# A change to a kernel

A Trainium2 kernel in raw Bass. Each change is traced through the code before it is run; then its result is given, and at the end why.

## The inputs

From the reference program:

~~~python
D_MODEL = 1024
BATCH = 1
SEQ = 1024
DEPTH = 2
ROPE_THETA = 10000.0
NORM_EPS = 1e-6
Q_BLOCK = 128
DIFF_HEADS = 4
DIFF_HEAD_DIM = 64
DIFF_QK_WIDTH = DIFF_HEADS * 2 * DIFF_HEAD_DIM
DIFF_WIDTH = DIFF_HEADS * 2 * DIFF_HEAD_DIM
DIFF_SUBLN_EPS = 1e-5
MLA_HEADS = 4
MLA_NOPE_DIM = 64
MLA_ROPE_DIM = 32
MLA_V_DIM = 64
MLA_Q_RANK = 256
MLA_KV_RANK = 128
MLA_WIDTH = MLA_HEADS * MLA_V_DIM
RET_HEADS = 4
RET_QK_DIM = 64
RET_V_DIM = 64
RET_CHUNK = 128
RET_QK_WIDTH = RET_HEADS * RET_QK_DIM
RET_WIDTH = RET_HEADS * RET_V_DIM
RET_GN_EPS = 1e-6
MIX_WIDTH = DIFF_WIDTH + MLA_WIDTH + RET_WIDTH
IN_SIZES = (DIFF_QK_WIDTH, DIFF_QK_WIDTH, DIFF_WIDTH,
            MLA_Q_RANK, MLA_KV_RANK, MLA_ROPE_DIM,
            RET_QK_WIDTH, RET_QK_WIDTH, RET_WIDTH, RET_WIDTH)
IN_COLS = sum(IN_SIZES)
FFN_HIDDEN = -(-8 * D_MODEL // (3 * 256)) * 256
kernel_name = "hybrid_diff_mla_retention_block"
_drawn_inputs = setup_inputs
def setup_inputs(seed: int = 0) -> dict:
    key = jax.random.key(seed)
    ks = jax.random.split(key, 24)
    f32 = jnp.float32
    L = DEPTH
    def dense(k, shape, fan_in):
        return jax.random.normal(k, shape, f32) * (fan_in ** -0.5)
    def gain(k, shape):
        return 1.0 + 0.01 * jax.random.normal(k, shape, f32)
    x = jax.random.normal(ks[0], (BATCH, SEQ, D_MODEL), f32)
    positions = (jnp.arange(SEQ, dtype=jnp.int32)[None, :]
                 + jax.random.randint(ks[1], (BATCH, 1), 0, 1024, dtype=jnp.int32))
    return {
        "x": x,
        "positions": positions,
        "attn_norm": gain(ks[2], (L, D_MODEL)),
        "w_in": dense(ks[3], (L, D_MODEL, IN_COLS), D_MODEL),
        "diff_lam_q1": 0.1 * jax.random.normal(ks[4], (L, DIFF_HEAD_DIM), f32),
        "diff_lam_k1": 0.1 * jax.random.normal(ks[5], (L, DIFF_HEAD_DIM), f32),
        "diff_lam_q2": 0.1 * jax.random.normal(ks[6], (L, DIFF_HEAD_DIM), f32),
        "diff_lam_k2": 0.1 * jax.random.normal(ks[7], (L, DIFF_HEAD_DIM), f32),
        "diff_subln": gain(ks[8], (L, 2 * DIFF_HEAD_DIM)),
        "mla_q_norm": gain(ks[9], (L, MLA_Q_RANK)),
        "mla_w_uq": dense(ks[10], (L, MLA_Q_RANK, MLA_HEADS * (MLA_NOPE_DIM + MLA_ROPE_DIM)), MLA_Q_RANK),
        "mla_kv_norm": gain(ks[11], (L, MLA_KV_RANK)),
        "mla_w_ukv": dense(ks[12], (L, MLA_KV_RANK, MLA_HEADS * (MLA_NOPE_DIM + MLA_V_DIM)), MLA_KV_RANK),
        "ret_gn_w": gain(ks[13], (L, RET_WIDTH)),
        "ret_gn_b": 0.01 * jax.random.normal(ks[14], (L, RET_WIDTH), f32),
        "w_out": dense(ks[15], (L, MIX_WIDTH, D_MODEL), MIX_WIDTH),
        "ffn_norm": gain(ks[16], (L, D_MODEL)),
        "w_gate": dense(ks[17], (L, D_MODEL, FFN_HIDDEN), D_MODEL),
        "w_up": dense(ks[18], (L, D_MODEL, FFN_HIDDEN), D_MODEL),
        "w_down": dense(ks[19], (L, FFN_HIDDEN, D_MODEL), FFN_HIDDEN),
        "final_norm": gain(ks[20], (D_MODEL,)),
    }
def setup_inputs(seed=0):
    import zlib
    import numpy as np
    out = dict(_drawn_inputs(seed))
    spreads = {}
    factors = {'attn_norm': 3.706,
     'diff_subln': 7.842,
     'mla_q_norm': 8.0,
     'mla_kv_norm': 8.0,
     'ret_gn_w': 8.0,
     'ret_gn_b': 8.0,
     'ffn_norm': 6.233,
     'final_norm': 5.914}
    for name, (base, spread) in spreads.items():
        noise = np.random.default_rng([zlib.crc32(name.encode()), seed]).standard_normal(out[name].shape)
        drawn = base * np.exp(spread * noise) if base else spread * noise
        out[name] = jnp.asarray(drawn.astype(out[name].dtype))
    for name, factor in factors.items():
        out[name] = (out[name] * factor).astype(out[name].dtype)
    return out
~~~

## The kernel

This version passes the check below. Parts that the changes do not touch are left out, as marked.

~~~python
import math
from contextlib import ExitStack
import numpy as np
import concourse.bass as bass
from concourse import mybir
F32 = mybir.dt.float32
F32R = mybir.dt.float32r
I32 = mybir.dt.int32
ALU = mybir.AluOpType
ACT = mybir.ActivationFunctionType
AX_X = mybir.AxisListType.X
P = 128
DEPTH = 2
SEQ = 1024
D = 1024
T = SEQ // P
KD = D // P
DESC = range(T - 1, -1, -1)
DIFF_HEADS, DIFF_DIM = 4, 64
MLA_HEADS, NOPE, ROPE, MLA_V = 4, 64, 32, 64
MLA_QK = NOPE + ROPE
# ... lines 22 to 26 left out
PAIRS = HALF // P
KH = KD // 2
DIFF_W = DIFF_HEADS * 2 * DIFF_DIM
RET_W = RET_HEADS * RET_DIM
COL_DQ, COL_DK, COL_DV = 0, DIFF_W, 2 * DIFF_W
# ... lines 32 to 40 left out
CH_DIFF, CH_MLA, CH_UKV, CH_RET, CH_OUT, CHUNKS = 0, 4, 5, 6, 8, 10
# ... lines 42 to 47 left out
NORM2_RINGS = 2 * KD + 2
RING = 2 * KD + 4 * (T + PT_RINGS) + (T + 4 * (2 * T + PT_RINGS)) + 2 * T + 2 * KD + NORM2_RINGS
# ... lines 50 to 72 stand in the diff
    for a in range(MLA_HEADS * T + 3):
        if 0 <= a - 1 < MLA_HEADS * T:
            ring += groups_of_four(T - 1 - (a - 1) % T)
        if 0 <= a - 3 < MLA_HEADS * T:
            ring += 1
            back[a - 3] = ring
        if a + T < MLA_HEADS * T:
            ring += 1
# ... lines 81 to 87 stand in the diff
    s_exp=2 * DIFF_HEADS * T + MLA_HEADS * T,
    inv_sum=ATT_UNITS, lam_ratio=DIFF_HEADS * T, p_ready=DIFF_HEADS * T, pv_done=ATT_UNITS, o_free=ATT_UNITS,
# ... lines 90 to 92 left out
    m_qrope=T, m_cn=T,
# ... lines 94 to 106 left out
SUM_CREDIT, STEP_CREDIT, X_CREDIT = 1, 1, T
# ... lines 108 to 112 left out
DN_STEPS = 7 * PAIRS
# ... lines 114 to 142 left out
def hybrid_block_kernel(nc, x, positions, attn_norm, w_in, diff_lam_q1, diff_lam_k1, diff_lam_q2, diff_lam_k2,
# ... lines 144 to 153 left out
    HT, WSLOT, XREG, EREG, MREG, CREG = 0, 64 * KB, 128 * KB, 160 * KB, 176 * KB, 200 * KB
    def sb(name, shape, dt, at):
        return nc.alloc_sbuf_tensor_at(name, shape, dt, offset=base + at)
# ... lines 157 to 163 left out
    w_diff = [weight(f"w_diff{i}", [P, KD, 3 * P], slots[i]) for i in range(2)]
# ... lines 165 to 197 left out
    m_q = sb("m_q", [P, T, MLA_HEADS, MLA_QK], F32, MREG)
    m_k = sb("m_k", [P, T, MLA_HEADS, MLA_QK], F32, MREG + 12 * KB)
    m_z = sb("m_z", [P, T, MLA_COLS], F32, slots[1] + 16 * KB)
    ct_hi = [sb(f"ct_hi{i}", [P, 3, P], F32R, slots[1] + (12, 29)[i] * KB) for i in range(2)]
# ... lines 202 to 209 stand in the diff
    gn_b = sb("gn_b", [P, RET_W], F32, HT + 63 * KB)
    rt_hi = [sb(f"rt_hi{i}", [P, 2, P], F32R, HT + (56 + i) * KB) for i in range(3)]
    rt_lo = [sb(f"rt_lo{i}", [P, 2, P], F32R, HT + (59 + i) * KB) for i in range(3)]
    rk_hi = [sb(f"rk_hi{i}", [P, P], F32R, EREG + 10 * KB + 512 * i) for i in range(2)]
    rk_lo = [sb(f"rk_lo{i}", [P, P], F32R, EREG + 11 * KB + 512 * i) for i in range(2)]
# ... lines 215 to 283 left out
    cos_m = keep("cos_m", [P, T, 16])
    sin_m = keep("sin_m", [P, T, 2, 16])
# ... lines 286 to 331 left out
    with ctx:
        ctx.enter_context(nc.allow_non_contiguous_dma(reason="columns of gains and positions, a few KB"))
        banks = ctx.enter_context(nc.psum_tensor("banks", [P, 8, 512], F32))
        S = {name: ctx.enter_context(nc.semaphore(name)) for name in PER}
# ... lines 336 to 347 left out
        def tile_of(unit):
            return T - 1 - unit % T
        DIFF_UNITS = DIFF_HEADS * T
# ... lines 351 to 369 left out
        def _(sp):
# ... lines 371 to 380 left out
            for L in range(DEPTH):
                def arrives(dst, src, name):
                    sp.dma_start(dst, src).then_inc(S[name], 16)
# ... lines 384 to 389 left out
                def load_columns(chunk, w, starts, width):
                    src = w_in[L].rearrange("(k p) n -> p k n", p=P)
                    for i, start in enumerate(starts):
                        arrives(w[:, :, i * width:(i + 1) * width], src[:, :, start:start + width],
                                f"w_in{slot(chunk)}")
                def load_diff(h):
                    load_columns(h, w_diff[h % 2][2], [c + h * P for c in (COL_DQ, COL_DK, COL_DV)], P)
                def load_ret(p):
                    load_columns(CH_RET + p, w_ret[2], [COL_RET + i * RET_W + p * P for i in range(4)], P)
# ... lines 399 to 406 stand in the diff
                    sp.wait_ge(S["x_done"], L * PER["x_done"] + done)
                    arrives(x_dram.rearrange("(t p) d -> p t d", p=P)[:, tiles, :], X[:, tiles, :], f"x_saved{half}")
# ... lines 409 to 523 left out
                for i in range(A_RING, DN_STEPS):
# ... lines 525 to 528 left out
                    load_a(i)
                    if i in rest:
# ... lines 531 to 536 stand in the diff
            sp.wait_ge(S["gu"], DEPTH * PER["gu"])
            sp.wait_ge(S["a_out"], DEPTH * PER["a_out"])
            sp.dma_start(final_gain[:], final_norm.partition_broadcast(P)).then_inc(S["final_in"], 16)
            for i, t in enumerate(NORM_TILES):
# ... lines 541 to 548 left out
        def _(pe):
# ... lines 550 to 560 left out
            def first_half(layer):
                pe.wait_ge(S["n_xn"], layer * PER["n_xn"] + T // 2)
# ... lines 563 to 569 left out
            for L in range(DEPTH):
                ring, freed = [KD], [0]
                def ring_empty():
                    if ring[0] > freed[0]:
                        pe.wait_ge(S["tr_free"], L * PER["tr_free"] + ring[0])
                    freed[0] = ring[0]
# ... lines 576 to 588 left out
                def project(u, t, chunk, w, n, parts=(0, 1)):
                    if 0 in parts:
                        pe.wait_ge(S["w_hi"], L * PER["w_hi"] + PARTS * (chunk + 1))
# ... lines 592 to 598 stand in the diff
                            pe.wait_ge(S["z_free"], L * PER["z_free"] + u - 1)
                    bank = banks[:, z_bank(u), 0:n]
                    for part in parts:
                        pairs = [pair for k in range(part * KD // 2, (part + 1) * KD // 2) for pair in
                                 split((ht_hi[:, k, tokens(t)], ht_lo[:, k, tokens(t)]), (w[0][:, k, :], w[1][:, k, :]))]
                        mm = products(bank, pairs, first=part == 0, last=part == 1)
# ... lines 605 to 613 stand in the diff
                        tr.then_inc(S["tr_done"], 1)
                def diff_project(u, part):
                    if 0 <= u < DIFF_UNITS:
                        project(u, tile_of(u), u // T, w_diff[u // T % 2], 3 * P, (part,))
# ... lines 618 to 678 left out
                def mla_up(u):
                    pe.wait_ge(S["w_hi"], L * PER["w_hi"] + CH_UKV + 1)
                    pe.wait_ge(S["w_lo"], L * PER["w_lo"] + CH_UKV)
# ... lines 682 to 690 left out
                    products(banks[:, 2 * (u % 2), 0:MLA_HEADS * MLA_QK], pairs)
                    products(banks[:, 2 * (u % 2) + 1, :], split((hi[:, 2, :], lo[:, 2, :]), (w_ukv[0][:], w_ukv[1][:])))\
                        .then_inc(S["u_done"], 1)
                for a in DIFF_STEPS:
# ... lines 695 to 700 stand in the diff
                    if a == DIFF_UNITS:
# ... lines 702 to 711 stand in the diff
                        pe.wait_ge(S["z_free"], L * PER["z_free"] + min(DIFF_UNITS, a + T - 1))
# ... lines 713 to 715 left out
                def mla_transpose(u):
                    h, t = u // T, tile_of(u)
                    if h == 0:
                        pe.wait_ge(S["m_qrope"], L * PER["m_qrope"] + u + 1)
# ... lines 720 to 983 left out
        def _(act):
# ... lines 985 to 990 left out
            act.activation(cos_m[:], cosarg[:, :, 32:48], ACT.Sin).then_inc(S["tab_act"], 1)
# ... lines 992 to 999 left out
            def high_first(layer):
                act.wait_ge(S["params_in"], layer * PER["params_in"] + PER["params_in"])
# ... lines 1002 to 1005 left out
            def weights_first(layer):
                act.wait_ge(S["w_in0"], layer * PER["w_in0"] + 16 * 3)
                for i in range(PARTS):
                    k = slice(i * KD // PARTS, (i + 1) * KD // PARTS)
                    act.activation(w_diff[0][0][:, k, :], w_diff[0][2][:, k, :], ACT.Copy).then_inc(S["w_hi"], 1)
# ... lines 1011 to 1014 left out
            for L in range(DEPTH):
                ring = [KD]
                def round_ring():
                    ring[0] += 1
                    act.wait_ge(S["tr_done"], L * PER["tr_done"] + ring[0])
                    return ring[0] - 1
                def round_weights(chunk, n_in, parts, whole=PARTS):
                    act.wait_ge(S[f"w_in{slot(chunk)}"], L * PER[f"w_in{slot(chunk)}"] + n_in)
                    for hi, raw in parts:
                        act.activation(hi, raw, ACT.Copy).then_inc(S["w_hi"], PARTS // whole)
                def square_rows(norm, i, t, ready, n):
                    act.wait_ge(S[ready], L * PER[ready] + n)
                    if norm * T + i:
                        act.wait_ge(S["n_sq"], L * PER["n_sq"] + norm * T + i)
# ... lines 1029 to 1035 left out
                def weights(chunk, parts=range(PARTS)):
# ... lines 1037 to 1040 left out
                    elif chunk == CH_UKV:
                        act.wait_ge(S["w_gain"], L * PER["w_gain"] + 1)
# ... lines 1043 to 1047 left out
                    step = KD // PARTS
                    round_weights(chunk, 16 * n, [(w[0][:, i * step:(i + 1) * step, :], w[2][:, i * step:(i + 1) * step, :])
                                                  for i in parts])
# ... lines 1051 to 1058 stand in the diff
                def diff_v(u):
                    if Z_MLA <= u < Z_MLA + T:
# ... lines 1061 to 1112 left out
                def mla_up(u):
# ... lines 1114 to 1120 left out
                    act.activation(m_v[:, t, :, 0, :], kvb[:, :, NOPE:], ACT.Copy).then_inc(S["m_vhi"], 1)
                    act.activation(m_q[:, t, :, 0:NOPE], qb[:, :, 0:NOPE], ACT.Copy)
                    act.activation(m_k[:, u, :, 0:NOPE], kvb[:, :, 0:NOPE], ACT.Copy).then_inc(S["m_nope"], 1)
                act.wait_ge(S["x_saved1"], L * PER["x_saved1"] + 16)
                for a in DIFF_STEPS:
# ... lines 1126 to 1128 left out
                    if 0 <= a - 1 < DIFF_UNITS:
                        high_probs(a - 1, tile_of(a - 1))
                    if DIFF_UNITS - 1 <= a <= DIFF_UNITS:
# ... lines 1132 to 1146 stand in the diff
                    if a == DIFF_UNITS:
                        mla_up(0)
# ... lines 1149 to 1349 left out
                act.wait_ge(S["u_c"], L * PER["u_c"] + PER["u_c"])
# ... lines 1351 to 1357 stand in the diff
                        for j in range(4):
                            act.activation(d_s1[:, j, :], banks[:, j, :], ACT.Copy).then_inc(S["d_s1"], 1)
                if L + 1 < DEPTH:
# ... lines 1361 to 1363 left out
            for i, t in enumerate(NORM_TILES):
                act.wait_ge(S["x_done"], (DEPTH - 1) * PER["x_done"] + X_CREDIT + i + 1)
# ... lines 1366 to 1373 left out
        def _(dve):
            dve.sem_inc(S["x_done"], X_CREDIT)
            dve.sem_inc(S["db_sum"], SUM_CREDIT)
# ... lines 1377 to 1392 left out
            for bits in (5, 13, 30, 50):
                part = round(left * 2.0 ** bits) / 2.0 ** bits
# ... lines 1395 to 1401 left out
            def scale_first(layer, half):
                dve.wait_ge(S["n_rstd"], layer * PER["n_rstd"] + (1 if half else 2))
                for j in range(4):
                    t = 4 * half + j
                    dve.tensor_scalar((rows if half else rows1)[:, j, :], X[:, t, :], row_rstd[:, t:t + 1], None, ALU.mult)\
                        .then_inc(S["n_xn"], 1)
            def low_first(layer, blocks):
                for k in blocks:
                    dve.wait_ge(S["tr_hi"], layer * PER["tr_hi"] + k + 1)
                    at_ = tokens(4, 4)
# ... lines 1412 to 1418 stand in the diff
                w.then_inc(S["w_lo0"], 1)
            dve.wait_ge(S["params_in"], PER["params_in"])
            scale_first(0, 1)
# ... lines 1422 to 1425 left out
            for L in range(DEPTH):
                ring, high = [KD], [KD]
# ... lines 1428 to 1432 left out
                def scale_rows(tiles, roots, halves=(rows, rows1)):
                    for t in tiles:
                        dve.wait_ge(S["n_rstd"], L * PER["n_rstd"] + roots)
                        dve.tensor_scalar(halves[t // 4][:, t % 4, :], X[:, t, :], row_rstd[:, t:t + 1], None, ALU.mult)\
                            .then_inc(S["n_xn"], 1)
# ... lines 1438 to 1448 left out
                for m in range(2):
                    if m:
                        dve.wait_ge(S["lam"], L * PER["lam"] + 1)
                    dve.tensor_tensor_reduce(lam_prod[:], lam_vec[:, 2 * m, :], lam_vec[:, 2 * m + 1, :], 1.0, 0.0, ALU.mult,
                                             ALU.add, lam_sum[:, m:m + 1]).then_inc(S["lam"], 1)
                def lambdas():
                    dve.wait_ge(S["lam"], L * PER["lam"] + 3)
                    dve.tensor_tensor(neg_lam[:], lam_exp[:, 1:2], lam_exp[:, 0:1], ALU.subtract).then_inc(S["lam"], 1)
                    dve.wait_ge(S["lam"], L * PER["lam"] + 4)
# ... lines 1458 to 1465 stand in the diff
                                                 ht_hi[:, k, at_].bitcast(F32), ALU.mult, ALU.subtract).then_inc(S["tr_free"], 1)
                def rotate(z, a, b, t):
                    dve.tensor_tensor(a[:].rearrange("p v s d -> p (v s) d"), z.rearrange("p (v d) -> p v d", d=32),
                                      cos_d[:, t, :].unsqueeze(1).to_broadcast([P, 8, 32]), ALU.mult)
                    return dve.tensor_tensor(b[:], z.rearrange("p (v s d) -> p v s d", v=4, s=2)[:, :, ::-1, :],
                                             sin_d[:, t].unsqueeze(1).to_broadcast([P, 4, 2, 32]), ALU.mult)
                def diff_rotate(u):
# ... lines 1473 to 1478 left out
                    rotate(bank[:, 0:2 * P], rope_a[u % 2], rope_b[u % 2], tile_of(u)).then_inc(S["rope_ab"], 1)
# ... lines 1480 to 1521 left out
                def take_output(dst, bank, width):
                    dve.tensor_reduce(dst, bank[:, 0:2 * width].rearrange("p (c d) -> p d c", c=2), AX_X, ALU.add).then_inc(S["o_free"], 1)
# ... lines 1524 to 1527 left out
                def mla_latents(half):
                    units = slice(4 * half, 4 * half + 4)
                    tiles = slice(4 - 4 * half, T - 4 * half)
                    dve.wait_ge(S["m_rstd"], L * PER["m_rstd"] + half + 1)
                    for u in range(T)[units]:
                        dve.tensor_scalar(m_z[:, u, 0:Q_RANK], m_z[:, u, 0:Q_RANK], m_rs[:, 0, u:u + 1], None, ALU.mult)
                        dve.tensor_scalar(m_z[:, u, Q_RANK:Q_RANK + KV_RANK], m_z[:, u, Q_RANK:Q_RANK + KV_RANK], m_rs[:, 1, u:u + 1],
                                          None, ALU.mult).then_inc(S["m_cn"], 1)
                    zr = m_z[:, units, Q_RANK + KV_RANK:MLA_COLS].rearrange("p u (s d) -> p u s d", s=2)
                    dve.tensor_tensor(mk_a[:, units], zr, cos_m[:, tiles, :][:, ::-1, :].unsqueeze(2).to_broadcast([P, 4, 2, 16]), ALU.mult)
                    dve.tensor_tensor(mk_b[:, units], zr[:, :, ::-1, :], sin_m[:, tiles][:, ::-1], ALU.mult).then_inc(S["m_kab"], 1)
# ... lines 1539 to 1542 left out
                for a in DIFF_STEPS:
# ... lines 1544 to 1549 left out
                        diff_maxima(a)
                    if 0 <= a - 1 < DIFF_UNITS:
# ... lines 1552 to 1563 stand in the diff
                        diff_maxima(a)
                    if 0 <= a < DIFF_UNITS:
                        combine(a)
                    if a == DIFF_UNITS - 2:
                        mla_latents(0)
                def mla_up(u):
                    t = tile_of(u)
                    dve.wait_ge(S["m_nope"], L * PER["m_nope"] + u + 1)
# ... lines 1572 to 1581 stand in the diff
                    t = tile_of(u)
                    r = low_ring()
# ... lines 1584 to 1598 left out
                def mla_back(a):
                    if 0 <= a < MLA_UNITS:
                        ring[0] += 1
                        dve.wait_ge(S["tr_done"], L * PER["tr_done"] + ring[0])
                        dve.wait_ge(S["o_out"], L * PER["o_out"] + DIFF_UNITS + a - 1)
# ... lines 1604 to 1613 stand in the diff
                        mla_low(u - 4)
# ... lines 1615 to 1631 left out
                def ret_inner(n):
# ... lines 1633 to 1638 left out
                    dve.tensor_tensor(r_at[:].rearrange("p (j n) -> p j n", j=2), banks[:, 0:2, 0:P], causal[:].unsqueeze(1).to_broadcast([P, 2, P]), ALU.mult).then_inc(S["r_at"], 1)
# ... lines 1640 to 1650 left out
                def ret_take(n):
# ... lines 1652 to 1655 left out
                    dve.tensor_reduce(r_sum[m % 3][:, i], banks[:, RET_OUT[0]:RET_OUT[1] + 1, 0:P].rearrange("p j (c d) -> p j d c", c=2),
                                      AX_X, ALU.add).then_inc(S["r_take"], 1)
# ... lines 1658 to 1717 left out
                def gu_sums(m, g, has_before):
# ... lines 1719 to 1722 left out
                    done = L * PER["f_sum"] + g * 8 + 4 * m
# ... lines 1724 to 1789 left out
                def gate_up(g, has_before, has_next):
                    for m in range(2):
# ... lines 1792 to 1799 left out
                        dve.tensor_tensor(u2[m][:], u1[m][:], b[1], ALU.add).then_inc(S["u_s2"], 1)
# ... lines 1801 to 1806 left out
                        dve.tensor_tensor(u3[m][:], u1[m][:], b[1], ALU.add).then_inc(S["u_s3"], 1)
# ... lines 1808 to 1815 left out
                        dve.tensor_tensor(u1[m][:], u3[m][:], b[2], ALU.add).then_inc(S["u_u1"], 1)
# ... lines 1817 to 1827 left out
                        dve.tensor_tensor(u2[m][:], u2[m][:], b[2], ALU.add).then_inc(S["u_c"], 1)
                def activation_sums(g):
                    after("a_1", g, 1, 1)
                    after("a_0", g, 1, 1)
                    done = L * PER["a_sum"] + g * 4
                    dve.tensor_tensor(as3[:], a0[0][:], a1[0][:], ALU.subtract).then_inc(S["a_sum"], 1)
                    dve.tensor_tensor(a1[0][:], a1[0][:], a1[1][:], ALU.add).then_inc(S["a_sum"], 1)
                    dve.wait_ge(S["a_sum"], done + 2)
                    dve.tensor_tensor(as2[:], a1[0][:], a0[0][:], ALU.subtract).then_inc(S["a_sum"], 1)
                    dve.wait_ge(S["a_sum"], done + 3)
# ... lines 1838 to 1845 left out
                def sums_down(i):
# ... lines 1847 to 1849 left out
                    done = L * PER["db_sum"] + dn_sums(i) + SUM_CREDIT
                    if p == 6:
# ... lines 1852 to 1854 left out
                        dve.tensor_tensor(wd11[:, k, :], wd(WD12, k), wd11[:, k, :], ALU.subtract).then_inc(S["db_sum"], 1)
                        dve.wait_ge(S["db_sum"], done - 1)
                        dve.tensor_tensor(raw, wd(WD22, k), wd11[:, k, :], ALU.subtract).then_inc(S["db_sum"], 1)
                    elif p == 7:
                        dve.tensor_tensor(raw, wd(WD22, k), wd(WD12, k), ALU.subtract).then_inc(S["db_sum"], 1)
                    elif p == 4:
                        dve.tensor_tensor(raw, wd(WD22, k), wd11[:, k, :], ALU.subtract).then_inc(S["db_sum"], 1)
                        dve.wait_ge(S["db_sum"], done - 1)
                        dve.tensor_tensor(raw, raw, wd(WD21, k), ALU.subtract).then_inc(S["db_sum"], 1)
                def take_down(p):
# ... lines 1865 to 1868 left out
                    for j in range(4):
                        left, right = slice(0, 512), slice(512, D)
                        if p == 6:
                            dve.wait_ge(S["d_s1"], L * PER["d_s1"] + 4)
                            dve.tensor_tensor(d_s2[:, j, :], d_s1[:, j, :], banks[:, 4 + j, :], ALU.add).then_inc(S["d_s2"], 1)
                        elif p == 2:
                            dve.tensor_tensor(X[:, j, left], X[:, j, left], banks[:, j, :], ALU.add).then_inc(S["d_x11"], 1)
                        elif p == 7:
                            dve.tensor_tensor(d_s1[:, j, :], d_s1[:, j, :], banks[:, 4 + j, :], ALU.add).then_inc(S["d_s3"], 1)
                        elif p == 5:
                            dve.wait_ge(S["d_x2"], L * PER["d_x2"] + 8)
                            dve.tensor_tensor(X[:, 4 + j, right], X[:, 4 + j, right], banks[:, j, :], ALU.add).then_inc(S["d_x22"], 1)
# ... lines 1881 to 1883 left out
                        elif p == 3:
                            dve.wait_ge(S["d_x12"], L * PER["d_x12"] + 4)
                            dve.wait_ge(S["d_x11"], L * PER["d_x11"] + 4)
                            dve.tensor_tensor(X[:, j, right], X[:, j, right], banks[:, j, :], ALU.add).then_inc(S["x_done"], 1)
# ... lines 1888 to 1901 stand in the diff
            for i, t in enumerate(NORM_TILES):
# ... lines 1903 to 1908 left out
        def _(pool):
            pool.memset(minus_half, -0.5).then_inc(S["half_ok"], 1)
            pool.wait_ge(S["half_ok"], 1)
# ... lines 1912 to 1919 stand in the diff
                        if norm:
                            pool.wait_ge(S["n_xn"], L * PER["n_xn"] + T)
                        pool.wait_ge(S["n_sq"], L * PER["n_sq"] + squared)
                        pool.sem_inc(S["passed"], 1)
                        pool.tensor_scalar(row_ms[:, cols], row_ss[:, cols], 1.0 / D, NORM_EPS, ALU.mult, ALU.add).then_inc(S["n_ms"], 1)
                        pool.wait_ge(S["n_ms"], L * PER["n_ms"] + done + i + 1)
                        inverse_root(row_rstd[:, cols], row_ms[:, cols]).then_inc(S["n_rstd"], 1)
                def weights(chunk, parts=range(PARTS)):
                    if chunk == CH_UKV:
                        pool.wait_ge(S["w_hi"], L * PER["w_hi"] + PARTS * (chunk + 1))
                        pool.tensor_tensor(w_uq[1][:], w_uq[2][:], w_uq[0][:].bitcast(F32), ALU.subtract)
                        pool.tensor_tensor(w_ukv[1][:], w_ukv[2][:], w_ukv[0][:].bitcast(F32), ALU.subtract).then_inc(S["w_lo"], 1)
# ... lines 1932 to 1934 left out
                    step = KD // PARTS
                    for i in parts:
                        pool.wait_ge(S["w_hi"], L * PER["w_hi"] + PARTS * chunk + i + 1)
                        k = slice(i * step, (i + 1) * step)
# ... lines 1939 to 1945 stand in the diff
                    return pool.tensor_tensor(dst[:] if copies > 1 else dst[:].unsqueeze(2), a, b, ALU.add)
# ... lines 1947 to 1952 left out
                def diff_root(a):
# ... lines 1954 to 1958 left out
                    pool.tensor_scalar(o_ms[:, b], o_ss[:, b], 1.0 / (2 * DIFF_DIM), SUBLN_EPS, ALU.mult, ALU.add).then_inc(S["o_ms"], 1)
# ... lines 1960 to 1966 left out
                    pool.tensor_tensor(d_mx[a % 2][:], d_sum[a % 2][:], o_rr[:, b].to_broadcast([P, P]), ALU.mult).then_inc(S["o_rr"], 1)
                    pool.wait_ge(S["o_rr"], L * PER["o_rr"] + a + 1)
                    pool.tensor_tensor(d_mx[a % 2][:], d_mx[a % 2][:], subln[:], ALU.mult).then_inc(S["o_out"], 1)
                def mla_roots(half):
# ... lines 1971 to 1974 left out
                    pool.tensor_scalar(m_msq[:, 1, units], m_ss[:, 1, units], 1.0 / KV_RANK, NORM_EPS, ALU.mult, ALU.add).then_inc(S["m_ms"], 1)
# ... lines 1976 to 1978 left out
                def mla_k_rotation(units, kab):
                    n = units.stop - units.start
                    pool.wait_ge(S["m_kab"], L * PER["m_kab"] + kab)
                    a, b = (x[:, units].rearrange("p u s d -> p u (s d)").unsqueeze(2).to_broadcast([P, n, MLA_HEADS, ROPE]) for x in (mk_a, mk_b))
                    pool.tensor_tensor(m_k[:, units, :, NOPE:], a, b, ALU.add).then_inc(S["m_krope"], 1)
# ... lines 1984 to 1997 stand in the diff
                    if a == DIFF_UNITS - 1:
                        mla_k_rotation(slice(0, 2), 1)
                    if a < DIFF_UNITS and a // T + 2 < CH_UKV and 3 <= a % T < 3 + PARTS:
                        weights(a // T + 2, [a % T - 3])
                    elif a == (CH_UKV - 2) * T + 1:
                        pool.wait_ge(S["w_in1"], L * PER["w_in1"] + 16 * 10)
# ... lines 2004 to 2006 left out
                        pool.tensor_scalar(w_ukv[2][:], w_ukv[2][:], kv_gain[:], None, ALU.mult).then_inc(S["w_gain"], 1)
                    elif a == (CH_UKV - 2) * T + 3:
# ... lines 2009 to 2015 stand in the diff
                mla_k_rotation(slice(6, T), 2)
                for u in range(3, T):
                    mla_q_rotation(tile_of(u))
                for step in range(MLA_UNITS + 3):
# ... lines 2020 to 2026 left out
                    if step - 1 in ret_unit_at:
                        n = ret_unit_at[step - 1]
                        pool.wait_ge(S["rope_ab"], L * PER["rope_ab"] + ROPE_RET + n + 1)
                        pool.tensor_tensor(r_rot[n], r_ab[0][:].rearrange("p v s d -> p v (s d)"),
                                           r_ab[1][:].rearrange("p v s d -> p v (s d)"), ALU.add).then_inc(S["rope_sum"], 1)
# ... lines 2032 to 2044 left out
                def ret_root(m):
# ... lines 2046 to 2050 left out
                    pool.tensor_tensor(r_ms[:, b, :].rearrange("p (i j) -> p i j", i=2), mv[:, b, :, 1].rearrange("p (i j) -> p i j", i=2),
                                       xz[:, p, 2:4].unsqueeze(1).to_broadcast([P, 2, 2]), ALU.add).then_inc(S["r_ms"], 1)
                    pool.wait_ge(S["r_ms"], L * PER["r_ms"] + m + 1)
                    inverse_root(r_rs[:, b, :], r_ms[:, b, :]).then_inc(S["r_rstd"], 1)
                def ret_finish(m):
# ... lines 2056 to 2063 left out
                    pool.tensor_tensor(r_norm[b][:], r_norm[b][:], bias, ALU.add).then_inc(S["r_gb"], 1)
# ... lines 2065 to 2071 left out
                def out_low(k):
                    pool.wait_ge(S["w_hi"], L * PER["w_hi"] + PARTS * CH_OUT + k // 2 + 1)
                    for n in (slice(0, 256), slice(256, 512)):
                        st = pool.tensor_tensor(w_o[0][1][:, k, n], w_o[0][2][:, k, n], w_o[0][0][:, k, n].bitcast(F32), ALU.subtract)
                    if k == KD - 1:
                        st.then_inc(S["w_lo"], 1)
# ... lines 2078 to 2104 left out
                def add_down(p):
# ... lines 2106 to 2108 left out
                    for j in range(4):
                        pool.wait_ge(S[taken], L * PER[taken] + j + 1)
                        if p == 6:
                            pool.tensor_tensor(X[:, j, 512:D], X[:, j, 512:D], d_s2[:, j, :], ALU.add).then_inc(S["d_x12"], 1)
                        else:
                            for cols in (slice(0, 512), slice(512, D)):
                                pool.tensor_tensor(X[:, 4 + j, cols], X[:, 4 + j, cols], d_s1[:, j, :], ALU.add).then_inc(S["d_x2"], 1)
# ... lines 2116 to 2150 left out
~~~

## The check

Each version is built for the chip and then run in the instruction-level simulator with its race detector on. The run must end, and the outputs must be finite and agree with the reference within bounds. A version can fail by a data race, a semaphore race, a deadlock, NaN or inf, wrong values, a read of memory that it has not written, or a refusal by the build. The simulator fills memory that was never written with NaN and refuses most reads of bytes that still belong to an earlier tile.

## Change 1, to the kernel above

~~~diff
--- before.py
+++ after.py
@@ -50,23 +50,26 @@
 PARTS = 4
 V_SLOTS = T + 2
 def diff_transposes(a):
+    if a < 3 - T:
+        return [0, 1] if a == 2 - T else []
     return [u for u in (a + T - 1,) if 0 <= u < DIFF_HEADS * T]
 def mla_roped(u):
     return 1 if u < 2 else 2 if u < 6 else 3
 def mla_scaled(u):
     return u // 4 + 1
 DIFF_STEPS = range(-T, DIFF_HEADS * T + 2)
-SECOND_HALF = {1 - T: range(KD // 2), 2 - T: range(KD // 2, KD)}
-SQUARE_STEP, TRANSPOSE_STEP = 4, 2
+SECOND_HALF = {(2 - T, 0): (0, 1), (2 - T, 1): (2, 3), (3 - T, 0): (4, 5), (3 - T, 1): (6, 7)}
+SQUARE_STEP, TRANSPOSE_STEP, FIRST_WEIGHTS_STEP = 6, 2, 70
 def diff_rings():
     ring, after = KD, {}
     for a in DIFF_STEPS:
-        ring += len(SECOND_HALF.get(a, ()))
+        ring += len(SECOND_HALF.get((a, 0), ()))
         if 0 <= a - 1 < DIFF_HEADS * T:
             ring += groups_of_four(T - 1 - (a - 1) % T)
         for u in diff_transposes(a):
             ring += 1
             after[u] = ring
+        ring += len(SECOND_HALF.get((a, 1), ()))
     return after
 def mla_back_rings():
     ring, back = 2 * KD + DIFF_HEADS * (T + PT_RINGS) + 2 * T, {}
@@ -81,7 +84,7 @@
     return back
 PER = dict(
     params_in=16 * 8, ret_in=16 * 3, x_saved0=16, x_saved1=16, x_back0=16, x_back1=16, mix_in=16,
-    w_in0=16 * (3 + 3 + 1 + 4 + 4 + 1), w_in1=16 * (3 + 3 + 4 + 1), w_gain=1, w_hi=PARTS * CHUNKS, w_lo=CHUNKS - 1, w_lo0=1,
+    w_in0=16 * (3 + 3 + 1 + 4 + 4 + 1), w_in1=16 * (3 + 3 + 4 + 1), w_gain=1, w_hi=PARTS * CHUNKS, w_lo=CHUNKS - 1, w_lo0=2,
     lam=5, n_sq=2 * T, n_ms=5, n_rstd=5, n_xn=2 * T, tr_done=RING, tr_hi=RING - NORM2_RINGS - MLA_HEADS * T, tr_free=RING - 1,
     z_done=Z_UNITS, z_free=Z_UNITS, rope_ab=6 * T, rope_sum=6 * T, v_hi=6 * T,
     s_done=2 * DIFF_HEADS * T + MLA_HEADS * T, s_max=2 * DIFF_HEADS * T + MLA_HEADS * T,
@@ -202,8 +205,8 @@
     ct_lo = [sb(f"ct_lo{i}", [P, 3, P], F32R, slots[1] + (12, 29)[i] * KB + 1536) for i in range(2)]
     mk_a = sb("mk_a", [P, T, 2, 16], F32, EREG + 11 * KB)
     mk_b = sb("mk_b", [P, T, 2, 16], F32, EREG + 15 * KB)
-    mq_a = sb("mq_a", [P, MLA_HEADS, 2, 16], F32, EREG + 5120)
-    mq_b = sb("mq_b", [P, MLA_HEADS, 2, 16], F32, EREG + 5632)
+    mq_a = [sb(f"mq_a{i}", [P, MLA_HEADS, 2, 16], F32, EREG + 5120 + 1024 * i) for i in range(2)]
+    mq_b = [sb(f"mq_b{i}", [P, MLA_HEADS, 2, 16], F32, EREG + 5632 + 1024 * i) for i in range(2)]
     m_square = sb("m_square", [P, Q_RANK], F32, MREG + 21 * KB)
     causal = sb("causal", [P, P], F32, slots[1] + 11 * KB + 512)
     gn_w = sb("gn_w", [P, RET_W], F32, HT + 62 * KB)
@@ -399,8 +402,9 @@
                 def load_out(c):
                     arrives(w_o[c][2][:], w_out[L].rearrange("(k p) n -> p k n", p=P)[:, :, c * 512:(c + 1) * 512],
                             f"w_in{c}")
-                sp.wait_ge(S["db_sum"], L * PER["db_sum"] + SUM_CREDIT)
-                load_diff(0)
+                if not L:
+                    sp.wait_ge(S["db_sum"], L * PER["db_sum"] + SUM_CREDIT)
+                    load_diff(0)
                 def save_x(half, done):
                     tiles = slice(4 * half, 4 * half + 4)
                     sp.wait_ge(S[f"x_in{half}"], 16)
@@ -531,6 +535,11 @@
                         load_wd(*rest[i])
                     if i == 13:
                         load_wd(WD21, "wd21", 1, 0)
+                    if i == FIRST_WEIGHTS_STEP and L + 1 < DEPTH:
+                        sp.wait_ge(S["db_sum"], (L + 1) * PER["db_sum"] + SUM_CREDIT)
+                        for j, c in enumerate((COL_DQ, COL_DK, COL_DV)):
+                            arrives(w_diff[0][2][:, :, j * P:(j + 1) * P], w_in[L + 1].rearrange("(k p) n -> p k n", p=P)[:, :, c:c + P],
+                                    "w_in0")
                     if 14 <= i < 14 + T:
                         t = i - 14
                         arrives(X[:, t, :], x_dram.rearrange("(t p) d -> t p d", p=P)[t], "x_again")
@@ -592,7 +601,7 @@
                         if chunk:
                             pe.wait_ge(S["w_lo"], L * PER["w_lo"] + chunk)
                         else:
-                            pe.wait_ge(S["w_lo0"], L * PER["w_lo0"] + 1)
+                            pe.wait_ge(S["w_lo0"], L * PER["w_lo0"] + PER["w_lo0"])
                         if u > T:
                             pe.wait_ge(S["z_free"], L * PER["z_free"] + u)
                         elif u >= 2:
@@ -605,9 +614,9 @@
                     if 1 in parts:
                         mm.then_inc(S["z_done"], 1)
                 ring_empty()
-                def second_half(blocks):
-                    pe.wait_ge(S["n_xn"], L * PER["n_xn"] + T)
-                    for k in blocks:
+                def second_half(a, part):
+                    for k in SECOND_HALF.get((a, part), ()):
+                        pe.wait_ge(S["n_xn"], L * PER["n_xn"] + T)
                         bank = take_ring()
                         for j in range(4):
                             tr = pe.transpose(bank[:, tokens(j)], rows1[:, j, tokens(k)], ident[:])
@@ -695,6 +704,9 @@
                     if 0 <= a < DIFF_UNITS and a % T:
                         diff_scores(a)
                     diff_project(a + T, 0)
+                    second_half(a, 0)
+                    if a == 4 - T:
+                        ring_empty()
                     diff_probs(a - 1)
                     if a >= DIFF_UNITS - 1 and a - DIFF_UNITS < 1:
                         mla_transpose_latents(a - DIFF_UNITS + 1)
@@ -702,10 +714,9 @@
                         mla_up(0)
                     if a % T:
                         diff_project(a + T, 1)
-                    if a in SECOND_HALF:
-                        second_half(SECOND_HALF[a])
                     for u in diff_transposes(a):
                         diff_transpose(u)
+                    second_half(a, 1)
                     if a % T == 0:
                         diff_project(a + T, 1)
                     if a >= T:
@@ -1051,8 +1062,8 @@
                 if L:
                     for i in range(T // 2, T):
                         square_first(L, i)
-                def high_second(blocks):
-                    for k in blocks:
+                def high_second(a, part):
+                    for k in SECOND_HALF.get((a, part), ()):
                         r = round_ring()
                         act.activation(ht_hi[:, k, tokens(0, 4)], banks[:, TR_BANKS[r % 2], :], ACT.Copy,
                                        scale=attn_gain[:, k:k + 1]).then_inc(S["tr_hi"], 1)
@@ -1132,15 +1143,15 @@
                         mla_high(a - DIFF_UNITS + 1)
                     if a == DIFF_UNITS:
                         mla_squares(T - 1)
+                    high_second(a, 0)
                     if a % T:
                         diff_exponentials(a)
                         diff_v(a + T)
-                    if a in SECOND_HALF:
-                        high_second(SECOND_HALF[a])
-                    if a == 1 - T:
+                    if a == 2 - T:
                         act.wait_ge(S["x_saved0"], L * PER["x_saved0"] + 16)
                     for u in diff_transposes(a):
                         diff_qk(u)
+                    high_second(a, 1)
                     if a % T == 0:
                         diff_v(a + T)
                     diff_square(a - 2)
@@ -1351,7 +1362,7 @@
                 act.activation(u2[1][:], u2[1][:], ACT.Silu).then_inc(S["u_g1"], 1)
                 for i in range(DN_EARLY, DN_STEPS):
                     down_high(i)
-                    if L + 1 < DEPTH and i >= DN_STEPS - SQUARE_STEP:
+                    if L + 1 < DEPTH and 0 <= i - DN_STEPS + SQUARE_STEP < T // 2:
                         square_first(L + 1, i - DN_STEPS + SQUARE_STEP)
                     if i == PAIRS + B_RING - 1:
                         act.wait_ge(S["d_step"], L * PER["d_step"] + (PAIRS + STEP_CREDIT))
@@ -1412,7 +1423,7 @@
                     dve.scalar_tensor_tensor(ht_lo[:, k, at_], banks[:, NORM_BANKS[k % 4], :], attn_gain[:, k:k + 1],
                                              ht_hi[:, k, at_].bitcast(F32), ALU.mult, ALU.subtract).then_inc(S["tr_free"], 1)
             def weights_first(layer):
-                for i in range(PARTS):
+                for i in range(PARTS // 2):
                     k = slice(i * KD // PARTS, (i + 1) * KD // PARTS)
                     dve.wait_ge(S["w_hi"], layer * PER["w_hi"] + i + 1)
                     w = dve.tensor_tensor(w_diff[0][1][:, k, :], w_diff[0][2][:, k, :], w_diff[0][0][:, k, :].bitcast(F32), ALU.subtract)
@@ -1458,8 +1469,8 @@
                     dve.tensor_tensor(neg_lam[:], neg_lam[:], lam_const[:, 0:1], ALU.subtract)
                     dve.tensor_scalar(subln[:], subln[:], lam_const[:, 1:2], None, ALU.mult).then_inc(S["lam"], 1)
                     dve.wait_ge(S["lam"], L * PER["lam"] + 5)
-                def low_second(blocks):
-                    for k in blocks:
+                def low_second(a, part):
+                    for k in SECOND_HALF.get((a, part), ()):
                         r = low_ring()
                         at_ = tokens(0, 4)
                         dve.scalar_tensor_tensor(ht_lo[:, k, at_], banks[:, TR_BANKS[r % 2], :], attn_gain[:, k:k + 1],
@@ -1552,12 +1563,12 @@
                         low_probs(tile_of(a - 1))
                     if DIFF_UNITS - 1 <= a <= DIFF_UNITS:
                         mla_low_latents(a - DIFF_UNITS + 1)
+                    low_second(a, 0)
                     if a % T:
                         diff_rotate(a + T)
-                    if a in SECOND_HALF:
-                        low_second(SECOND_HALF[a])
                     for u in diff_transposes(a):
                         diff_low(u)
+                    low_second(a, 1)
                     if a % T == 0:
                         diff_rotate(a + T)
                     if a % T == 0:
@@ -1572,10 +1583,10 @@
                     qb = banks[:, 2 * (u % 2), 0:MLA_HEADS * MLA_QK].rearrange("p (h d) -> p h d", h=MLA_HEADS)
                     kvb = banks[:, 2 * (u % 2) + 1, :].rearrange("p (h d) -> p h d", h=MLA_HEADS)
                     qr = qb[:, :, NOPE:].rearrange("p h (s d) -> p h s d", s=2)
-                    if u >= 1:
-                        dve.wait_ge(S["m_qrope"], L * PER["m_qrope"] + u)
-                    dve.tensor_tensor(mq_a[:], qr, cos_m[:, t, :].unsqueeze(1).unsqueeze(1).to_broadcast([P, MLA_HEADS, 2, 16]), ALU.mult)
-                    dve.tensor_tensor(mq_b[:], qr[:, :, ::-1, :], sin_m[:, t].unsqueeze(1).to_broadcast([P, MLA_HEADS, 2, 16]),
+                    if u >= 2:
+                        dve.wait_ge(S["m_qrope"], L * PER["m_qrope"] + u - 1)
+                    dve.tensor_tensor(mq_a[u % 2][:], qr, cos_m[:, t, :].unsqueeze(1).unsqueeze(1).to_broadcast([P, MLA_HEADS, 2, 16]), ALU.mult)
+                    dve.tensor_tensor(mq_b[u % 2][:], qr[:, :, ::-1, :], sin_m[:, t].unsqueeze(1).to_broadcast([P, MLA_HEADS, 2, 16]),
                                       ALU.mult).then_inc(S["m_qab"], 1)
                     dve.tensor_tensor(m_v[:, t, :, 1, :], kvb[:, :, NOPE:], m_v[:, t, :, 0, :].bitcast(F32), ALU.subtract).then_inc(S["u_free"], 1)
                 def mla_low(u):
@@ -1604,10 +1615,11 @@
                         dve.tensor_reduce(m_sum[a % 2][:], banks[:, TR_BANKS[(ring[0] - 1) % 2], 0:P].rearrange("p (c d) -> p d c", c=2), AX_X, ALU.add)\
                             .then_inc(S["tr_free"], 1)
                 mla_up(0)
-                mla_latents(1)
                 for u in range(3, T + 4):
                     if u <= T:
                         mla_low_latents(u - 1)
+                    if u == 4:
+                        mla_latents(1)
                     if u < T + 2:
                         mla_up(u - 2)
                     if u >= 4:
@@ -1888,14 +1900,15 @@
                 for i in range(DN_EARLY, DN_STEPS):
                     if i + 1 < DN_STEPS:
                         sums_down(i + 1)
+                    if i == DN_STEPS - 1 and L + 1 < DEPTH:
+                        scale_first(L + 1, 1)
                     down_low(i)
                     e = i - B_RING + 1
                     if e > 0 and e % PAIRS == 0 and e // PAIRS > 1:
                         take_down(DN_ORDER[e // PAIRS - 1])
                 if L + 1 < DEPTH:
+                    dve.wait_ge(S["params_in"], (L + 2) * PER["params_in"])
                     weights_first(L + 1)
-                    dve.wait_ge(S["params_in"], (L + 2) * PER["params_in"])
-                    scale_first(L + 1, 1)
                     low_first(L + 1, range(KD))
                 take_down(3)
             dve.wait_ge(S["final_in"], 16)
@@ -1912,8 +1925,8 @@
             def inverse_root(out_, in_):
                 return pool.tensor_tensor(out_, in_, minus_half[:, 0:in_.shape[1]], ALU.pow)
             for L in range(DEPTH):
-                def inverse_roots(norm, groups, done):
-                    squared = norm * T
+                def inverse_roots(norm, groups, done, squared=0):
+                    squared += norm * T
                     for i, (start, end) in enumerate(groups):
                         cols = slice(start, end)
                         squared += end - start
@@ -1939,7 +1952,21 @@
                         st = pool.tensor_tensor(w[1][:, k, :], w[2][:, k, :], w[0][:, k, :].bitcast(F32), ALU.subtract)
                         if i == PARTS - 1:
                             st.then_inc(S["w_lo"], 1)
-                inverse_roots(0, [(4, T), (0, 4)], 0)
+                inverse_roots(0, [(4, T)], 0)
+                for i in range(PARTS // 2, PARTS):
+                    k = slice(i * KD // PARTS, (i + 1) * KD // PARTS)
+                    if L:
+                        pool.wait_ge(S["w_hi"], L * PER["w_hi"] + i + 1)
+                        w = pool.tensor_tensor(w_diff[0][1][:, k, :], w_diff[0][2][:, k, :], w_diff[0][0][:, k, :].bitcast(F32), ALU.subtract)
+                if L:
+                    w.then_inc(S["w_lo0"], 1)
+                inverse_roots(0, [(0, 4)], 1, 4)
+                if not L:
+                    for i in range(PARTS // 2, PARTS):
+                        k = slice(i * KD // PARTS, (i + 1) * KD // PARTS)
+                        pool.wait_ge(S["w_hi"], i + 1)
+                        w = pool.tensor_tensor(w_diff[0][1][:, k, :], w_diff[0][2][:, k, :], w_diff[0][0][:, k, :].bitcast(F32), ALU.subtract)
+                    w.then_inc(S["w_lo0"], 1)
                 def rotation(n, a, b, dst, copies):
                     pool.wait_ge(S["rope_ab"], L * PER["rope_ab"] + n + 1)
                     a, b = (x[:].rearrange("p v s d -> p v (s d)").unsqueeze(2).to_broadcast([P, 4, copies, 64]) for x in (a, b))
@@ -1984,14 +2011,14 @@
                 def mla_q_rotation(t):
                     u = T - 1 - t
                     pool.wait_ge(S["m_qab"], L * PER["m_qab"] + u + 1)
-                    pool.tensor_tensor(m_q[:, t, :, NOPE:], mq_a[:].rearrange("p h s d -> p h (s d)"), mq_b[:].rearrange("p h s d -> p h (s d)"),
-                                       ALU.add).then_inc(S["m_qrope"], 1)
+                    pool.tensor_tensor(m_q[:, t, :, NOPE:], mq_a[u % 2][:].rearrange("p h s d -> p h (s d)"),
+                                       mq_b[u % 2][:].rearrange("p h s d -> p h (s d)"), ALU.add).then_inc(S["m_qrope"], 1)
                 for a in DIFF_STEPS:
                     diff_rotation(a + T)
                     if a == DIFF_UNITS:
                         mla_roots(1)
-                    if a == DIFF_UNITS + 1:
                         mla_q_rotation(tile_of(0))
+                        mla_q_rotation(tile_of(1))
                     diff_root(a - 2)
                     if a == DIFF_UNITS - 3:
                         mla_roots(0)
@@ -2009,7 +2036,6 @@
                         weights(CH_UKV)
                 pool.wait_ge(S["pv_done"], L * PER["pv_done"] + DIFF_UNITS)
                 mla_k_rotation(slice(2, 6), 2)
-                mla_q_rotation(tile_of(1))
                 mla_q_rotation(tile_of(2))
                 pool.wait_ge(S["mix_out0"], L * PER["mix_out0"] + 16 * DIFF_HEADS * T // 2)
                 pool.wait_ge(S["mix_out1"], L * PER["mix_out1"] + 16 * DIFF_HEADS * T // 2)
~~~

### Trace

1. Hunks in order.
- `diff_transposes`, `SECOND_HALF`, `diff_rings`: ring order for units 0 and 1 and eight blocks, `TR_BANKS`; `SQUARE_STEP` 6, `FIRST_WEIGHTS_STEP` 70.
- `w_lo0=2`.
- `mq_a`, `mq_b` become pairs, EREG+5120 to +7168.
- SP: first diff weights of layer 1 load at down step 70; `load_diff(0)` only for layer 0.
- PE: `w_lo0` wait, `second_half(a, part)`, a `ring_empty()` at a=4-T.
- ACT: `high_second` in two parts, `x_saved0` wait at 2-T, squares two steps earlier.
- DVE: `weights_first` halved, `low_second` split, `mla_up` indices and wait, `mla_latents(1)` later, `scale_first(L+1, 1)` before the last `down_low`.
- Pool: `inverse_roots` split, low half of the first weights, rotations 0 and 1 earlier.

2. Ring order, T=8, KD=8. `diff_transposes`: a=-8 and -7 give [], -6 gives [0, 1], -5 gives [2], -4 gives [3]. No unit is lost or doubled. PE at -6 takes blocks 0,1, units 0,1, blocks 2,3; at -5 blocks 4,5, unit 2, blocks 6,7. ACT calls `high_second(a, 0)`, `diff_qk(u)`, `high_second(a, 1)`, the same sequence. DVE: `low_second(a, 0)`, `diff_low(u)`, `low_second(a, 1)`, the same. The probs rings start at a=1, so their place relative to part 0 cannot matter. `diff_rings` adds part 0 before and part 1 after the transposes, so `after[0]`=KD+3, `after[1]`=KD+4, `after[2]`=KD+9, agreeing with PE. The total is unchanged, so `RING` holds.

3. Can PE read `ht` before it is written? Unit 4 (tile 3) is the first in the second half, at a=-4. `diff_project(4, 0)` precedes the new `ring_empty()` and reads k=0..3. Those blocks are rings KD+1, +2, +5, +6. Later rings go up to KD+11 in two banks; `take_ring` is left out, but reusing two banks implies older rings freed. k=4..7 belong to part 1, called after `ring_empty()`, which waits `tr_free` for every ring. DVE increments `tr_free` only after its low part, which reads `ht_hi`, so both halves are complete. That added line covers block 7, which would otherwise be exposed.

4. Could that `ring_empty()` or the reorder hang? At -6 PE issues project(2,0), blocks 0,1, project(2,1), transposes 0,1. ACT does blocks 0,1, then `diff_v(2)`, whose unit PE finishes without needing anything later from ACT. DVE does blocks 0,1 and `diff_rotate(2)`. Unit 1's sum comes from Pool's step -7. At -4 all rings needed are freed at DVE step -5, which needs unit 3's projection, issued by PE at -5. No cycle.

5. `x_saved0` wait: `diff_qk(0)` now stands at -6 after the wait, so the guard moves with it. `diff_v(2)` now precedes the wait; `diff_v(0)` and `diff_v(1)` preceded it before as well, under `x_saved1`. The placement of the v slots is left out. X reads by DVE: block 0 needs `n_xn` at T, and ACT passes blocks 0,1 before `diff_qk(0)`, so the scaling has read X.

6. `w_lo0`: DVE increments once after parts 0,1, Pool once after parts 2,3, and PE waits for both (2, then 4 in layer 1). Only the full count is awaited, so either order of arrival serves. Layer 1 increments need weights loaded long after PE's layer 0 wait. Pool's increment is on its second instruction; the Trainium skill's GPSIMD page says each core goes through its instructions in turn on its own partitions and that completion joins all eight, so the first is covered too. Pool reads `w[2]` and `w[0]` after `w_hi` i+1=3, 4. Operands are SBUF.

7. `inverse_roots`: the second call has done=1, squared=4+0, waits `n_sq` 8 and `n_ms` 2. Counts agree with the former loop. In layer 1 Pool waits `w_hi` between the groups; ACT gives it in `weights_first(1)`, ahead of the second squares. ACT waits only on SP's load. No cycle.

8. SP at step 70: FFN_HIDDEN is 2816, so HALF=1408, PAIRS=11, DN_STEPS=77. Sums exist only for p in 6, 7, 4; the last product is p=3 (`take_down(3)` ends the layer), steps 66 to 76. So all `db_sum` increments come by `sums_down(65)`, issued at DVE step 64, and `load_a(70)` is already issued. SP therefore does not block itself. Is the raw area still read? The old load had the same `db_sum` wait but also followed `load_a(76)`. The map of wd buffers and A_RING are left out; with p=3 under way after step 66, the buffer of p=4 is the plausible occupant. `w_in0` gains 48 for layer 1 once, since `if not L` removes the other issue.

9. Squares at i=71..74. They wait `x_done` of tiles 4 to 7, from `take_down` at i=65+B_RING. ACT has done `down_high(71)`, so DVE can go through step 71; this needs B_RING ≤ 6, whose value is left out. `scale_first(1, 1)` at DVE step 76 waits `n_rstd`, from four squares, which ACT issues by i=74, before needing DVE step 76. Pool's layer 0 tail, `add_down` of 6 and 7, is earlier. `scale_first` writes `rows` before `down_low(76)` reads its operands; where `rows` lies is left out. `low_first` still follows the `params_in` wait.

10. `mq` pairs: each is 4*2*16*4=512 bytes; a0 5120, b0 5632, a1 6144, b1 6656, ending 7168, disjoint among themselves and from rk (10 KB) and mk (11 and 15 KB). Others in EREG are left out. DVE at u=2 waits `m_qrope` 1, which frees slot 0; u=3 waits 2; u=7 waits 6. Correct for two slots.

11. Pool at a=DIFF_UNITS waits `m_qab` 1 and 2 before `diff_root(30)` and `diff_root(31)`. DVE gives 2 in `mla_up(1)`, after its loop, needing `m_nope` 2 from ACT after `diff_square(31)`. Would that square need `diff_root(30)`? The buffers shown, `d_sum[a % 2]` and `d_mx[a % 2]`, alternate, so unit 31 needs only `diff_root(29)`, done at a=31. The waits inside `diff_square` are left out. The write of `m_q` tile 6 lost the `pv_done` wait in front of it, but `m_qab` 2 follows `m_nope` 2, hence ACT's own write of that tile.

12. `mla_latents(1)` at u=4 comes after `mla_low_latents(3)`, which needs only `m_cn` up to 4, and before unit 4 at u=5. Pool's `mla_k_rotation(slice(2, 6), 2)` gets `m_kab` 2 there; `mla_up(2)` in that same trip needs `m_qrope` 1 only. `mla_up(4)` needs `m_qrope` 3, after the k rotation; no cycle.

13. Weighing: no printed line yields a fault. What remains is unseen: the memory map around step 70 and `rows`, B_RING, and `diff_square`. The riskiest new access is the read of `ht` block 7 by unit 4, closed by `if a == 4 - T: ring_empty()`. The forecast is a pass; failing that, a data race from the earlier load or scaling, or a hang of Pool at step 11, would be met first.

Verdict before the run: it passes the check (chance of passing: 73 in 100).

### Result

The version passed the check. It also gave the right result on a Trainium2 chip.

## Why change 1 passed

A near version failed with a data race:

~~~text
RaceCondition: Single-core race (core 0)
READ(ht_hi_49) without proper synchronization with prior op WRITE(ht_hi_49) which is Activation instruction #43, but this READ is only synchronized with Activation instructions through #42.
Prior Instruction I-14066 : ACT Activation wait:S[tr_done]>=18 out=[dt.float32r@ht_hi_49_set+6144:[[8192, 128], [1, 512]]] in=[dt.float32@banks_set+3072:[[4096, 128], [1, 512]], 0, dt.float32@stats_303_set+18:[[208, 128], [1, 1]], 0] func=ActivationFunctionType.Copy  update:S[tr_hi]++1
[cut]
~~~

From that version to this one:

~~~diff
--- before.py
+++ after.py
@@ -706,4 +706,6 @@
                     diff_project(a + T, 0)
                     second_half(a, 0)
+                    if a == 4 - T:
+                        ring_empty()
                     diff_probs(a - 1)
                     if a >= DIFF_UNITS - 1 and a - DIFF_UNITS < 1:
~~~

The tightest place is PE's first use of the second-half tokens. Unit 4 (tile 3) is projected at a=-4, and its part 1 reads `ht_hi` and `ht_lo` for k=4..7.

The new `SECOND_HALF` issues blocks 6 and 7 at a=3-T=-5, after unit 2's transpose. With KD=8 the rings are: blocks 0,1 at 9,10; units 0,1 at 11,12; blocks 2,3 at 13,14; blocks 4,5 at 15,16; unit 2 at 17; blocks 6,7 at 18,19. No later ring precedes unit 4's part 1.

In the near version the unordered write is the ACT copy with `wait:S[tr_done]>=18`, at `ht_hi_49_set+6144`. Ring 18 is block 6, and 6144 is 6*1024, agreeing with k=6. The reading instruction is not printed; likely it is PE's projection of unit 4.

The only differing lines are `if a == 4 - T:` and `ring_empty()`. They wait for `tr_free` 19. DVE raises that after its own subtraction reads `ht_hi`, so both halves are written. This rule comes from the code.

In the kernel before change 1 block 7 was ring 17, followed by units 1 and 2 at 18 and 19. Two banks make a wait for 17 likely there; `take_ring` is left out. The chip run gave the right result.

The trace in hindsight. The forecast was right. Step 3 decided it, quoting the wait that matters. Step 3 is narrow where it says the line "covers block 7, which would otherwise be exposed": the near version's message shows block 6 (ring 18) exposed as well; block 7 (ring 19) alone is not run. Step 13 repeats that narrowness.

Recounted and holding: rings KD+1 to KD+11, DN_STEPS 77, squares at 71..74, `mq` end 7168, `n_sq` 8 and `n_ms` 2.

Steps 8, 9 and 11 rested on left-out lines: buffer use at step 70, B_RING ≤ 6, the place of `rows`, the waits in `diff_square`. The result settles these as harmless in the runs made.

To carry over. When transposed blocks are moved later in a shared two-bank ring, count the rings issued between each block and its first reader, since the reader may have been ordered only through later ring waits; check that an explicit wait replaces them.
